# Two-layer transformer: three attention branches, cross-attention, gated FFN

A Trainium2 kernel in Tile, and a series of changes to it. Each change is traced through the code, then its result is given.

The kernel runs two layers over 256 tokens; each 128-token half is a Python generator, `program(0)` or `program(1)`, and a loop over the weight chunks advances the second a few chunks behind the first. Each weight chunk is loaded by DMA, split into a rounded `hi` and a remainder `lo` by ScalarE and VectorE, and multiplied in three TensorE products that accumulate in PSUM. The attention branches are generators too: `bg_step` advances the first of them once per chunk, `later` holds deferred actions, and `flush` finishes a branch before its output is used. Working tiles come from pools whose tags have a fixed number of slots, such as 8 for `t2k` and 3 for `tp`. Reads and writes of the tiles give the synchronisation, and the tiles of one tag take their slots in the order of their first writes in the code.

## The inputs

The reference program's inputs, by name, type and shape:

~~~text
x: float32 [1, 256, 1024]
mem: float32 [1, 256, 1024]
norm_mix: float32 [2, 1024]
w_in: float32 [2, 1024, 8004]
rel_bias_a: float32 [2, 8, 320]
lambda_vecs: float32 [2, 4, 64]
subln_b: float32 [2, 128]
w_up_a: float32 [2, 512, 1024]
w_up_b: float32 [2, 512, 1024]
w_up_c: float32 [2, 512, 1024]
w_out: float32 [2, 1024, 1024]
norm_cross: float32 [2, 1024]
w_q_x: float32 [2, 1024, 256]
w_kv_x: float32 [2, 1024, 512]
w_o_x: float32 [2, 256, 1024]
norm_ffn: float32 [2, 1024]
w_gu: float32 [2, 1024, 5632]
w_down: float32 [2, 2816, 1024]
mem_norm: float32 [1024]
final_norm: float32 [1024]
~~~

## The kernel

This version passes the check below.

~~~python
import math
from collections import deque
from contextlib import ExitStack, nullcontext
import numpy as np
import concourse.bacc as bacc
import concourse.bass as bass
import concourse.tile as tile
from concourse import mybir
from concourse.masks import make_identity
F32 = mybir.dt.float32
F32R = mybir.dt.float32r
AF = mybir.ActivationFunctionType
ALU = mybir.AluOpType
AX = mybir.AxisListType
P = 128
D = 1024
DEPTH = 2
SEQ = 256
DFF = 2816
EPS = 1e-6
BIG = 1e30
PICKED = -float(2.0 ** 127)
NEVER = -1.5 * float(2.0 ** 127)
WBUFS = 9
X2BUFS = 4
T2K = 8
LAG = 5
NT_TAGS = ('sc', 'sc')
SC_TAGS = ('sc',), ('tp', 'sc')
URGENT = (60, 30)
FIRST = ("Cv", "idx", "Cq", "Ck"), ("idx", "Cq", "Ck", "Cv")
FIRST_STEPS = (1, 1, 1, 1, 2, 2)
LAG_OF = {(l, name): i + 1 for l in range(DEPTH) for i, name in enumerate(FIRST[l])}
WARM = 5
RAWBUFS = 4
AHEAD = 1
LATE = 2
RAW_AHEAD = 4
Q_A, K_A, V_A = 0, 512, 1024
Q_B, K_B, V_B = 1536, 2048, 2560
Q_C, K_C, V_C = 3072, 3584, 4096
IDX = 4608
GATES = 4932
class Group:
    def __init__(self, name, layer, src, rows, cols):
        self.name, self.layer, self.src = name, layer, src
        self.cols = cols
        self.n = sum(n for _, n in cols)
        self.kts = rows // P
        step = min(1024 // self.n, self.kts)
        self.steps = [min(step, self.kts - k) for k in range(0, self.kts, step)]
        if (name, layer) == (FIRST[0][0], 0):
            self.steps = FIRST_STEPS
        self.chunks = []
class Chunk:
    def __init__(self, group, kt0, nkt, off):
        self.group, self.kt0, self.nkt, self.off = group, kt0, nkt, off
def make_plan():
    groups, chunks = {}, []
    off = 0
    def add(name, layer, src, rows, *cols):
        nonlocal off
        g = Group(name, layer, src, rows, cols)
        groups[(layer, name)] = g
        for i, nkt in enumerate(g.steps):
            c = Chunk(g, sum(g.steps[:i]), nkt, off)
            c.index = len(chunks)
            off += P * nkt * g.n
            chunks.append(c)
            g.chunks.append(c)
    for l in range(DEPTH):
        for name in FIRST[l]:
            c, n = {"idx": (IDX, 324), "Cq": (Q_C, 512), "Ck": (K_C, 512), "Cv": (V_C, 512)}[name]
            add(name, l, "w_in", D, (c, n))
        for br, cols in (("B", (Q_B, K_B, V_B)), ("A", (Q_A, K_A, V_A))):
            for nm, c in zip("qkv", cols):
                add(br + nm, l, "w_in", D, (c, 512))
        for br, gi, up in (("C", 2, "w_up_c"), ("B", 1, "w_up_b"), ("A", 0, "w_up_a")):
            for h in range(2):
                add(f"g{br}{h}", l, "w_in", D, (GATES + gi * D + h * 512, 512))
            for h in range(2):
                add(f"u{br}{h}", l, up, 512, (h * 512, 512))
        for h in range(2):
            add(f"out{h}", l, "w_out", D, (h * 512, 512))
        add("mk", l, "w_kv_x", D, (0, 256))
        add("xq", l, "w_q_x", D, (0, 256))
        add("mv", l, "w_kv_x", D, (256, 256))
        for h in range(2):
            add(f"xo{h}", l, "w_o_x", 256, (h * 512, 512))
        for f in range(5):
            add(f"fg{f}", l, "w_gu", D, (f * 512, 512))
            add(f"fu{f}", l, "w_gu", D, (DFF + f * 512, 512))
        add("fgu", l, "w_gu", D, (2560, 256), (DFF + 2560, 256))
        for h in range(2):
            add(f"fd{h}", l, "w_down", DFF, (h * 512, 512))
    return groups, chunks, off
def body(nc, tc, a, out, ctx):
    groups, chunks, _ = make_plan()
    PS = bass.MemoryType.PSUM
    cst = ctx.enter_context(tc.tile_pool(name="cst", bufs=1))
    wp = ctx.enter_context(tc.tile_pool(name="wp", bufs=1))
    sb = ctx.enter_context(tc.tile_pool(name="sb", bufs=1))
    sm = ctx.enter_context(tc.tile_pool(name="sm", bufs=1))
    ps = ctx.enter_context(tc.tile_pool(name="ps", bufs=1, space=PS))
    V, S, T = nc.vector, nc.scalar, nc.tensor
    uid = [0]
    def nm(s):
        uid[0] += 1
        return f"{s}_{uid[0]}"
    def t2k(dtype=F32):
        return sb.tile([P, 512], dtype, name=nm("t"), tag="t2k", bufs=T2K)
    def small(n=8):
        return sm.tile([P, n], F32, name=nm("s"), tag=f"small{n}", bufs=24)
    def psum(tag):
        return ps.tile([P, 512], F32, name=nm(tag), tag=tag, bufs={"acc": 3, "tp": 3, "sc": 2}[tag])
    def heads(ap, n):
        return ap.rearrange("p (h d) -> p h d", h=n)
    xres = [[cst.tile([P, 512], F32, name=f"x{t}{h}") for h in range(2)] for t in range(2)]
    ctab = cst.tile([P, 312], F32, name="ctab")
    nc.scalar.dma_start(ctab[:, 0:56], a["ctab"][:, 0:56])
    gT = ctab[:, 0:56]
    cos2 = [ctab[:, 56 + t * 64:120 + t * 64] for t in range(2)]
    sin2 = [ctab[:, 184 + t * 64:248 + t * 64] for t in range(2)]
    def load(dst, src):
        tc.keep_in_program_order(nc.sync.dma_start(dst, src))
    def load_T(src, t):
        halves = []
        for h in range(2):
            tl = t2k()
            load(tl, a[src][t, h])
            halves.append(tl)
        return halves
    def load_x(t):
        for h in range(2):
            load(xres[t][h], a["x"][t * P:(t + 1) * P, h * 512:(h + 1) * 512])
    warm = cst.tile([P, 2], F32, name="warm")
    V.memset(warm[:, 0:1], 0.0)
    busy = t2k()
    V.memset(busy[:, 0:256], 1.0)
    S.activation(warm[:, 1:2], warm[:, 0:1], AF.Exp)
    idle = psum("tp")
    for _ in range(WARM):
        T.matmul(idle[:, 0:256], busy[:, 0:P], busy[:, 0:256], start=True, stop=True)
    ident = cst.tile([P, P], F32, name="ident")
    make_identity(nc, ident)
    raws, splits = {}, {}
    raw_next, split_next = [0], [0]
    def load_raw(c):
        g = c.group
        n = c.nkt * g.n
        if c.index < 4:
            r = sb.tile([P, 512], F32, name=nm("m"), tag=f"m{c.index % 2}", bufs=11)
        else:
            r = wp.tile([P, 1024], F32, name=nm("wr"), tag="wr", bufs=RAWBUFS)
        nc.sync.dma_start(r[:, :n], a["w"][c.off:c.off + P * n].rearrange("(p f) -> p f", p=P))
        raws[c.index] = r
    def split_chunk(i):
        c = chunks[i]
        n = c.nkt * c.group.n
        r = raws.pop(i)
        hi = wp.tile([P, 1024], F32R, name=nm("wh"), tag="wh", bufs=WBUFS)
        lo = wp.tile([P, 1024], F32R, name=nm("wl"), tag="wl", bufs=WBUFS)
        S.activation(hi[:, :n], r[:, :n], AF.Copy)
        V.tensor_tensor(lo[:, :n], r[:, :n], hi[:, :n].bitcast(F32), op=ALU.subtract)
        splits[i] = (hi, lo)
        split_next[0] = i + 1
    def ensure(index):
        while split_next[0] <= min(index + AHEAD, len(chunks) - 1):
            i = split_next[0]
            while raw_next[0] <= min(i + RAW_AHEAD - 1, len(chunks) - 1):
                load_raw(chunks[raw_next[0]])
                raw_next[0] += 1
            split_chunk(i)
    xT_in = [t2k() for _ in range(4)]
    load_raw(chunks[0])
    for o in (0, 256):
        load(xT_in[0][:, o:o + 256], a["xT"][0][:, o:o + 256])
    load_raw(chunks[1])
    load(xT_in[1], a["xT"][1])
    load_raw(chunks[2])
    load_raw(chunks[3])
    for i in range(2, 4):
        load(xT_in[i], a["xT"][i])
        load_raw(chunks[i + 2])
    load_raw(chunks[6])
    load_raw(chunks[7])
    load_x(0)
    load_raw(chunks[8])
    load_x(1)
    load(ctab[:, 56:312], a["ctab"][:, 56:312])
    raw_next[0] = 9
    mhalf = cst.tile([P, 8], F32, name="mhalf")
    nc.gpsimd.memset(mhalf, -0.5)
    cmask = cst.tile([P, 256], F32, name="cmask")
    nc.gpsimd.memset(cmask, 0.0)
    nc.gpsimd.memset(cmask[0:64, 192:256], -BIG)
    def line():
        before = []
        def add(ins):
            if before:
                tc.add_manual_dep(ins.ins, before[-1].ins.name,
                                  mybir.DependencyInfo(mybir.DependencyClass.NoSync, mybir.DependencyReason.DATA),
                                  reason="line")
            before.append(ins)
            return ins
        return add
    def split(hi, lo, src, scale=None):
        if scale is None:
            S.activation(hi, src, AF.Copy)
            V.tensor_tensor(lo, src, hi.bitcast(F32), op=ALU.subtract)
        else:
            S.activation(hi, src, AF.Copy, scale=scale)
            V.scalar_tensor_tensor(lo, src, scale, hi.bitcast(F32), op0=ALU.mult, op1=ALU.subtract)
    def trans4(src, n=4, tag="tp"):
        tp = psum(tag)
        for i in range(n):
            T.transpose(tp[:, i * P:(i + 1) * P], src[:, i * P:(i + 1) * P], ident)
        return tp
    class Lhs:
        def __init__(self):
            self.blocks = []
        def add(self, hi, lo, n):
            for i in range(n):
                self.blocks.append((hi[:, i * P:(i + 1) * P], lo[:, i * P:(i + 1) * P]))
    def split_tiles(t, tag, bufs):
        return (sb.tile([P, 512], F32R, name=nm("xh"), tag=f"{tag}{t}", bufs=bufs),
                sb.tile([P, 512], F32R, name=nm("xl"), tag=f"{tag}{t}", bufs=bufs))
    def normed_T(t, halves, gvec, alloc=None):
        lhs = Lhs()
        for h in range(2):
            src = halves[h]() if callable(halves[h]) else halves[h]
            hi, lo = (alloc(F32R), alloc(F32R)) if alloc else split_tiles(t, "x2_", X2BUFS)
            for i in range(4):
                seg = slice(i * P, (i + 1) * P)
                g = gT[:, gvec * 8 + h * 4 + i:gvec * 8 + h * 4 + i + 1]
                S.activation(hi[:, seg], src[:, seg], AF.Copy, scale=g)
                V.scalar_tensor_tensor(lo[:, seg], src[:, seg], g, hi[:, seg].bitcast(F32),
                                       op0=ALU.mult, op1=ALU.subtract)
            lhs.add(hi, lo, 4)
        return lhs
    def x_T(t):
        return [lambda h=h: trans4(xres[t][h], 4, NT_TAGS[h]) for h in range(2)]
    def square_half(ssq, h, src):
        junk = t2k()
        S.activation(junk, src, AF.Square, scale=1.0 / 32.0, accum_out=ssq[:, h:h + 1])
    def make_rstd(ssq):
        ms, r = small(), small()
        V.scalar_tensor_tensor(ms[:, 0:1], ssq[:, 0:1], EPS, ssq[:, 1:2], op0=ALU.add, op1=ALU.add)
        nc.gpsimd.tensor_tensor(r[:, 0:1], ms[:, 0:1], mhalf[:, 0:1], op=ALU.pow)
        return r
    def scaled(r, f):
        o = small()
        V.tensor_scalar(o[:, 0:1], r[:, 0:1], f, None, op0=ALU.mult)
        return o
    def rope(dst, src, nh, rs, t):
        tmp = t2k()
        d3, s3, t3 = heads(dst, nh), heads(src, nh), heads(tmp[:, :nh * 64], nh)
        cb = cos2[t].unsqueeze(1).to_broadcast([P, nh, 64])
        V.scalar_tensor_tensor(t3[:, :, 0:32], s3[:, :, 32:64], rs[:, 0:1],
                               sin2[t][:, 0:32].unsqueeze(1).to_broadcast([P, nh, 32]), op0=ALU.mult, op1=ALU.mult)
        V.scalar_tensor_tensor(t3[:, :, 32:64], s3[:, :, 0:32], rs[:, 0:1],
                               sin2[t][:, 32:64].unsqueeze(1).to_broadcast([P, nh, 32]), op0=ALU.mult, op1=ALU.mult)
        V.scalar_tensor_tensor(d3, s3, rs[:, 0:1], cb, op0=ALU.mult, op1=ALU.mult)
        V.tensor_tensor(dst, dst, tmp[:, :nh * 64], op=ALU.add)
    def urgent(t):
        return tc.high_priority(offset=URGENT[t]) if URGENT[t] else nullcontext()
    first = [Lhs(), Lhs()]
    for p in range(4):
        hi, lo = split_tiles(p // 2, "x2_", X2BUFS)
        for b in (2 * p, 2 * p + 1):
            seg = slice(b % 2 * 256, b % 2 * 256 + 256)
            g = gT[:, b:b + 1]
            S.activation(hi[:, seg], xT_in[p][:, seg], AF.Copy, scale=g)
            V.scalar_tensor_tensor(lo[:, seg], xT_in[p][:, seg], g, hi[:, seg].bitcast(F32),
                                   op0=ALU.mult, op1=ALU.subtract)
            if b < 2:
                split_chunk(b)
        for b in range(2):
            for t in range(2):
                o = b * 256 + t * P
                first[t].blocks.append((hi[:, o:o + P], lo[:, o:o + P]))
    shared = [dict() for _ in range(DEPTH)]
    rsm = [None, None]
    def program(t):
        bg = deque()
        later = deque()
        def bg_step():
            for _ in range(len(later)):
                later.popleft()()
            while bg:
                try:
                    next(bg[0])
                    return
                except StopIteration:
                    bg.popleft()
        def defer(act, n=1):
            later.append((lambda: defer(act, n - 1)) if n else act)
        def flush(gen):
            while later:
                later.popleft()()
            while gen in bg:
                bg_step()
        def s2(dtype=F32):
            return sb.tile([P, 512], dtype, name=nm("m"), tag=f"m{t}", bufs=11)
        def products(g, c, lhs, acc, cols, start, stop):
            hi, lo = splits[c.index]
            for j in range(c.nkt):
                xh, xl = lhs.blocks[c.kt0 + j]
                seg = slice(j * g.n + cols.start, j * g.n + cols.stop)
                T.matmul(acc, xh, hi[:, seg], start=start and j == 0, stop=False)
                T.matmul(acc, xh, lo[:, seg], start=False, stop=False)
                T.matmul(acc, xl, hi[:, seg], start=False, stop=stop and j == c.nkt - 1)
        def mm(g, pairs, part=slice(None)):
            cs = g.chunks[part]
            for i, c in enumerate(cs):
                yield
                ensure(c.index)
                for lhs, acc in pairs:
                    products(g, c, lhs, acc[:, :g.n], slice(0, g.n), i == 0, i == len(cs) - 1)
                bg_step()
        def skip(g):
            for c in g.chunks:
                yield
                bg_step()
        nkb = t + 1
        nk = nkb * P
        hpu = 512 // nk
        def scores(qT, kTs, pairs, tag="sc"):
            banks = [psum(tag), psum(tag)]
            for j, b in enumerate(pairs):
                for kb in range(nkb):
                    for half, sc in enumerate(banks):
                        o = half * 64
                        T.matmul(sc[:, j * nk + kb * P:j * nk + (kb + 1) * P], qT[o:o + 64, b * P:(b + 1) * P],
                                 kTs[kb](o, b), start=True, stop=True)
            return banks
        def blocks_of(tl):
            return lambda o, b: tl[o:o + 64, b * P:(b + 1) * P]
        def softmax_parts(sc, add_of, hs):
            e, nmax, ssum = t2k(), small(), small()
            for j, h in enumerate(hs):
                seg = slice(j * nk, (j + 1) * nk)
                V.tensor_tensor_reduce(out=e[:, seg], in0=sc[:, seg], in1=add_of(h), scale=-1.0, scalar=3e38,
                                       op0=ALU.add, op1=ALU.min, accum_out=nmax[:, j:j + 1])
            for j, h in enumerate(hs):
                seg = slice(j * nk, (j + 1) * nk)
                S.activation(e[:, seg], e[:, seg], AF.Exp, scale=-1.0, bias=nmax[:, j:j + 1],
                             accum_out=ssum[:, j:j + 1])
            return e, ssum
        def turn_over(e):
            S.copy(e, trans4(e))
            return [e[:, i * P:(i + 1) * P] for i in range(4)]
        def pv(eT, vs, hs, nblk):
            o = psum("tp")
            for j, h in enumerate(hs):
                for kb in range(nblk):
                    T.matmul(o[:, j * P:(j + 1) * P], eT[j * nblk + kb],
                             vs[kb][:, h * P:(h + 1) * P], start=kb == 0, stop=kb == nblk - 1)
            return o
        def pv_T(eTs, vs, pairs, nblk):
            in_line = line()
            o = psum("tp")
            with tc.high_priority(offset=150):
                for j, b in reversed(list(enumerate(pairs))):
                    for half in (1, 0):
                        c = (2 * b + half) * 64
                        for kb in reversed(range(nblk)):
                            in_line(T.matmul(o[half * 64:half * 64 + 64, j * P:(j + 1) * P], vs[kb][:, c:c + 64],
                                             eTs[half][j * nblk + kb], start=kb == nblk - 1, stop=kb == 0))
            return o
        def normalise(e, ssum, n, w):
            r = small()
            V.reciprocal(r[:, :n], ssum[:, :n])
            for j in range(n):
                V.tensor_scalar(e[:, j * w:(j + 1) * w], e[:, j * w:(j + 1) * w], r[:, j:j + 1], None, op0=ALU.mult)
        def attn_heads(qT, kTs, vs, add_of):
            turned = [[], []]
            units = [list(range(u * hpu, (u + 1) * hpu)) for u in range(4 // hpu)]
            banks = [scores(qT, kTs, pairs, tag) for pairs, tag in zip(units, SC_TAGS[t])]
            es = []
            for pairs, bank in zip(units, banks):
                es.append([softmax_parts(bank[half], add_of, [2 * b + half for b in pairs]) for half in range(2)])
                yield
            for both in es:
                for e, ssum in both:
                    normalise(e, ssum, hpu, nk)
                yield
                for half in range(2):
                    turned[half] += turn_over(both[half][0])
                    yield
            o = pv_T(turned, vs, range(4), nkb)
            S.copy(qT, o)
            yield
        def attn_A(l, qT):
            st = shared[l]
            bias = st["bias"]
            lo = 1 - t
            def add_of(h):
                return bias[:, h * 256 + lo * P:(h + 1) * 256]
            yield from attn_heads(qT, [blocks_of(st[("kA", k)]) for k in range(nkb)], [st[("vA", k)] for k in range(nkb)], add_of)
        def attn_C(l, qT, qiT, kiTs, wi):
            st = shared[l]
            work = sb.tile([P, 256], F32, name=nm("work"), tag=f"work{t}", bufs=1)
            hpi = min(hpu, 2)
            for u in range(2 // hpi):
                pairs = list(range(u * hpi, (u + 1) * hpi))
                banks = scores(qiT, [lambda o, b, k=k: k[o:o + 64, :] for k in kiTs], pairs)
                rls = []
                for half in range(2):
                    rl = t2k()
                    S.activation(rl[:, :hpi * nk], banks[half][:, :hpi * nk], AF.Relu)
                    rls.append(rl)
                for j, b in enumerate(pairs):
                    for half in range(2):
                        h = 2 * b + half
                        seg = rls[half][:, j * nk:(j + 1) * nk]
                        if h == 0:
                            V.tensor_scalar(work[:, :nk], seg, wi[:, 0:1], None, op0=ALU.mult)
                        else:
                            V.scalar_tensor_tensor(work[:, :nk], seg, wi[:, h:h + 1], work[:, :nk],
                                                   op0=ALU.mult, op1=ALU.add)
                yield
            V.memset(work[0:64, nk - 64:nk], NEVER)
            for _ in range(8):
                m8 = small()
                V.max(out=m8, in_=work[:, :nk])
                V.match_replace(out=work[:, :nk], in_to_replace=m8, in_values=work[:, :nk], imm_value=PICKED)
                yield
            V.tensor_scalar(work[:, :nk], work[:, :nk], PICKED, -BIG, op0=ALU.not_equal, op1=ALU.mult)
            yield from attn_heads(qT, [blocks_of(st[("kC", k)]) for k in range(nkb)], [st[("vC", k)] for k in range(nkb)],
                                  lambda h: work[:, :nk])
        def attn_B(l, qT):
            st = shared[l]
            kTs = [blocks_of(st[("kB", k)]) for k in range(nkb)]
            vs = [st[("vB", k)] for k in range(nkb)]
            ssq = small()
            units = [list(range(u * hpu, (u + 1) * hpu)) for u in range(4 // hpu)]
            banks = [scores(qT, kTs, hs, tag) for hs, tag in zip(units, SC_TAGS[t])]
            parts = []
            for hs, bank in zip(units, banks):
                parts.append([softmax_parts(bank[m], lambda h: cmask[:, 256 - nk:256], hs) for m in range(2)])
                yield
            for u, hs in enumerate(units):
                (e1, s1), (e2, s2_) = parts[u]
                r1, r2 = small(), small()
                V.reciprocal(r1[:, :hpu], s1[:, :hpu])
                V.reciprocal(r2[:, :hpu], s2_[:, :hpu])
                V.tensor_scalar(r2[:, :hpu], r2[:, :hpu], st["nlam"], None, op0=ALU.mult)
                for j in range(hpu):
                    seg = slice(j * nk, (j + 1) * nk)
                    V.tensor_scalar(e2[:, seg], e2[:, seg], r2[:, j:j + 1], None, op0=ALU.mult)
                    V.scalar_tensor_tensor(e1[:, seg], e1[:, seg], r1[:, j:j + 1], e2[:, seg],
                                           op0=ALU.mult, op1=ALU.add)
                yield
                eT = turn_over(e1)
                yield
                o = pv(eT, vs, hs, nkb)
                junk = t2k()
                for j, h in enumerate(hs):
                    S.activation(junk[:, j * P:(j + 1) * P], o[:, j * P:(j + 1) * P], AF.Square,
                                 scale=1.0 / math.sqrt(128.0), accum_out=ssq[:, h:h + 1])
                S.copy(qT[:, u * hpu * P:(u + 1) * hpu * P], o[:, :hpu * P])
                yield
            ms, r = small(), small()
            V.tensor_scalar(ms[:, 0:4], ssq[:, 0:4], EPS, None, op0=ALU.add)
            nc.gpsimd.tensor_tensor(r[:, 0:4], ms[:, 0:4], mhalf[:, 0:4], op=ALU.pow)
            for h in range(4):
                V.scalar_tensor_tensor(qT[:, h * P:(h + 1) * P], qT[:, h * P:(h + 1) * P], r[:, h:h + 1], st["subln"],
                                       op0=ALU.mult, op1=ALU.mult)
            yield
        def o_T(o, br):
            src = trans4(o) if br == "B" else o
            hi, lo = split_tiles(t, "o2_", 2)
            split(hi, lo, src)
            lhs = Lhs()
            lhs.add(hi, lo, 4)
            return lhs
        def residual(h, acc):
            with urgent(t):
                V.tensor_tensor(xres[t][h], xres[t][h], acc, op=ALU.add)
        def next_norm(gvec):
            with urgent(t):
                lhs = normed_T(t, x_T(t), gvec)
            ssq = small()
            for h in range(2):
                square_half(ssq, h, xres[t][h])
            return lhs, make_rstd(ssq)
        for l in range(DEPTH):
            st = shared[l]
            G = {name: g for (gl, name), g in groups.items() if gl == l}
            if l == 0:
                xn = first[t]
            else:
                xn, rs = next_norm(l * 3)
                rs8 = scaled(rs, 0.125)
                rsh = scaled(rs, 0.5)
            def constants():
                lam_init = 0.8 - 0.6 * math.exp(-0.3 * l)
                lv, d1, d2 = t2k(), small(), small()
                load(lv[:, 0:256], a["lam"][l])
                l3 = heads(lv[:, 0:256], 4)
                V.tensor_tensor(l3[:, 0, :], l3[:, 0, :], l3[:, 1, :], op=ALU.mult)
                V.tensor_tensor(l3[:, 1, :], l3[:, 2, :], l3[:, 3, :], op=ALU.mult)
                V.tensor_reduce(d1[:, 0:2], l3[:, 0:2, :], axis=AX.X, op=ALU.add)
                S.activation(d1[:, 0:2], d1[:, 0:2], AF.Exp)
                nlam = cst.tile([P, 1], F32, name=f"nlam{l}")
                V.scalar_tensor_tensor(nlam, d1[:, 1:2], -lam_init, d1[:, 0:1], op0=ALU.add, op1=ALU.subtract)
                st["nlam"] = nlam
                sl = cst.tile([P, P], F32, name=f"subln{l}")
                load(sl, a["subln"][l])
                V.tensor_scalar(sl, sl, 1.0 - lam_init, None, op0=ALU.mult)
                st["subln"] = sl
                bias = sb.tile([P, 2048], F32, name=nm("bias"), tag="bias", bufs=1)
                load(bias, a["bias"][l])
                V.memset(bias[0:64].rearrange("p (h k) -> p h k", h=8)[:, :, 192:256], -BIG)
                st["bias"] = bias
            qkiT = sb.tile([P, 384], F32, name=nm("qkiT"), tag=f"qki{t}", bufs=1)
            st[("kI", t)] = qkiT[:, 256:384]
            wi = small()
            def indexer(acc):
                qi, ki = t2k(), t2k()
                rope(qi[:, :256], acc[:, :256], 4, rs8, t)
                rope(ki[:, :64], acc[:, 256:320], 1, rs, t)
                V.tensor_copy(ki[:, 64:128], ki[:, 0:64])
                V.tensor_scalar(wi[:, 0:4], acc[:, 320:324], rs[:, 0:1], 0.5, op0=ALU.mult, op1=ALU.mult)
                def turn_idx():
                    tp = psum("tp")
                    for i in range(2):
                        T.transpose(tp[:, i * P:(i + 1) * P], qi[:, i * P:(i + 1) * P], ident)
                    T.transpose(tp[:, 256:384], ki[:, 0:128], ident)
                    S.copy(qkiT, tp[:, 0:384])
                defer(turn_idx, 3 if l == 0 else 1)
            branches = {}
            for br in "CBA":
                if br == "B" and t == 0:
                    constants()
                ts_ = {}
                for name in FIRST[l] if br == "C" else [br + x for x in "qkv"]:
                    begin = l == 0 and name == FIRST[0][0]
                    acc = psum("tp" if begin else "acc")
                    for i, _ in enumerate(mm(G[name], [(xn, acc)])):
                        if begin and i == 5:
                            ssq = small()
                            for h in range(2):
                                square_half(ssq, h, xres[t][h])
                            rs = make_rstd(ssq)
                            rs8 = scaled(rs, 0.125)
                            rsh = scaled(rs, 0.5)
                        yield
                    if name == "idx":
                        indexer(acc)
                        continue
                    nme = name[1]
                    dst = s2()
                    if nme == "v":
                        def take(dst=dst, acc=acc, rs=rs):
                            S.activation(dst, acc, AF.Copy, scale=rs[:, 0:1])
                        if begin:
                            later.append(take)
                        else:
                            take()
                    else:
                        r_ = rs8 if nme == "q" else rs
                        tok = t2k()
                        if br == "A":
                            S.activation(tok, acc, AF.Copy, scale=r_[:, 0:1])
                        else:
                            rope(tok, acc, 8, r_, t)
                        def turn(tok=tok, dst=dst):
                            S.copy(dst, trans4(tok))
                        defer(turn)
                    ts_[nme] = dst
                    if nme != "q":
                        st[(nme + br, t)] = dst
                if br == "C":
                    gen = attn_C(l, ts_["q"], qkiT[:, 0:256], [st[("kI", k)] for k in range(nkb)], wi)
                elif br == "B":
                    gen = attn_B(l, ts_["q"])
                else:
                    gen = attn_A(l, ts_["q"])
                branches[br] = (gen, ts_["q"])
                defer(lambda gen=gen: bg.append(gen))
            y = None
            for br in "CBA":
                gts = []
                for h in range(2):
                    acc = psum("acc")
                    yield from mm(G[f"g{br}{h}"], [(xn, acc)])
                    g_ = s2()
                    S.activation(g_, acc, AF.Tanh, scale=rsh[:, 0:1])
                    gts.append(g_)
                gen, o = branches[br]
                flush(gen)
                with urgent(t):
                    oT = o_T(o, br)
                for h in range(2):
                    acc = psum("acc")
                    yield from mm(G[f"u{br}{h}"], [(oT, acc)])
                    with urgent(t) if br == "A" else nullcontext():
                        V.scalar_tensor_tensor(gts[h], gts[h], 1.0, acc, op0=ALU.add, op1=ALU.mult)
                        if br != "C":
                            V.tensor_tensor(y[h], y[h], gts[h], op=ALU.add)
                if br == "C":
                    y = gts
            yT = Lhs()
            with urgent(t):
                for h in range(2):
                    tp = trans4(y[h])
                    hi, lo = split_tiles(t, "x2_", X2BUFS)
                    split(hi, lo, tp, 0.5)
                    yT.add(hi, lo, 4)
            if t == 0:
                memT = []
                for m in range(2):
                    if l == 0:
                        sq = small()
                        for h in range(2):
                            tl = t2k()
                            load(tl, a["mem"][m * P:(m + 1) * P, h * 512:(h + 1) * 512])
                            square_half(sq, h, tl)
                        rm = make_rstd(sq)
                        keep = cst.tile([P, 1], F32, name=f"rsm{m}")
                        V.tensor_copy(keep, rm[:, 0:1])
                        rsm[m] = keep
                    mh = load_T("memT", m)
                    memT.append(normed_T(m, mh, 6, s2))
            for h in range(2):
                acc = psum("acc")
                yield from mm(G[f"out{h}"], [(yT, acc)])
                residual(h, acc)
            xc, rs = next_norm(l * 3 + 1)
            rs8 = scaled(rs, 0.125)
            if t == 0:
                kxT = sb.tile([P, 512], F32, name=nm("kxT"), tag="kxT", bufs=1)
                st["kxT"] = kxT
                accs = [psum("acc"), psum("acc")]
                yield from mm(G["mk"], list(zip(memT, accs)))
                for m in range(2):
                    tok = t2k()
                    S.activation(tok[:, :256], accs[m][:, :256], AF.Copy, scale=rsm[m])
                    tp = trans4(tok, 2)
                    S.copy(heads(kxT, 2)[:, :, m * P:(m + 1) * P], heads(tp[:, :256], 2))
            else:
                yield from skip(G["mk"])
            kxT = st["kxT"]
            acc = psum("acc")
            yield from mm(G["xq"], [(xc, acc)])
            with urgent(t):
                qx, qxT = t2k(), t2k()
                S.activation(qx[:, :256], acc[:, :256], AF.Copy, scale=rs8[:, 0:1])
                tp = trans4(qx, 2)
                S.copy(qxT[:, :256], tp[:, :256])
                banks = [psum("sc"), psum("sc")]
                for half in range(2):
                    for b in range(2):
                        o = half * 64
                        T.matmul(banks[half][:, b * 256:(b + 1) * 256], qxT[o:o + 64, b * P:(b + 1) * P],
                                 kxT[o:o + 64, b * 256:(b + 1) * 256], start=True, stop=True)
                es = []
                for half in range(2):
                    sc = banks[half]
                    nmax, ssum = small(), small()
                    V.tensor_reduce(nmax[:, 0:2], heads(sc, 2), axis=AX.X, op=ALU.max, negate=True)
                    e = s2()
                    for j in range(2):
                        S.activation(e[:, j * 256:(j + 1) * 256], sc[:, j * 256:(j + 1) * 256], AF.Exp,
                                     bias=nmax[:, j:j + 1], accum_out=ssum[:, j:j + 1])
                    normalise(e, ssum, 2, 256)
                    es.append(e)
            if t == 0:
                vx = sb.tile([P, 512], F32, name=nm("vx"), tag="vx", bufs=1)
                st["vx"] = vx
                accs = [psum("acc"), psum("acc")]
                yield from mm(G["mv"], list(zip(memT, accs)))
                for m in range(2):
                    S.activation(vx[:, m * 256:(m + 1) * 256], accs[m][:, :256], AF.Copy, scale=rsm[m])
            else:
                yield from skip(G["mv"])
            vx = st["vx"]
            with urgent(t):
                eTs = [turn_over(e) for e in es]
                tp = pv_T(eTs, [vx[:, 0:256], vx[:, 256:512]], [0, 1], 2)
                hi, lo = split_tiles(t, "o2_", 2)
                split(hi[:, :256], lo[:, :256], tp[:, :256])
            oxT = Lhs()
            oxT.add(hi, lo, 2)
            for h in range(2):
                acc = psum("acc")
                yield from mm(G[f"xo{h}"], [(oxT, acc)])
                residual(h, acc)
            xf, rs = next_norm(l * 3 + 2)
            rsh = scaled(rs, 0.5)
            rr2 = small()
            V.tensor_tensor(rr2[:, 0:1], rs[:, 0:1], rsh[:, 0:1], op=ALU.mult)
            hT = Lhs()
            for f in range(6):
                th, hh = t2k(), t2k()
                n = 512 if f < 5 else 256
                if f < 5:
                    ga = psum("acc")
                    yield from mm(G[f"fg{f}"], [(xf, ga)])
                    S.activation(th, ga, AF.Tanh, scale=rsh[:, 0:1])
                    V.scalar_tensor_tensor(th, th, 1.0, ga, op0=ALU.add, op1=ALU.mult)
                    ua = psum("acc")
                    yield from mm(G[f"fu{f}"], [(xf, ua)])
                else:
                    ga = psum("acc")
                    yield from mm(G["fgu"], [(xf, ga)])
                    S.activation(th[:, :n], ga[:, :n], AF.Tanh, scale=rsh[:, 0:1])
                    V.scalar_tensor_tensor(th[:, :n], th[:, :n], 1.0, ga[:, :n], op0=ALU.add, op1=ALU.mult)
                    ua = ga[:, n:2 * n]
                V.scalar_tensor_tensor(hh[:, :n], th[:, :n], rr2[:, 0:1], ua[:, :n], op0=ALU.mult, op1=ALU.mult)
                tp = trans4(hh, n // P)
                if f < 5:
                    hi, lo = s2(F32R), s2(F32R)
                else:
                    both = s2(F32R)
                    hi, lo = both[:, 0:256], both[:, 256:512]
                split(hi[:, :n], lo[:, :n], tp[:, :n])
                hT.add(hi, lo, n // P)
            ssq = small()
            xg, junk = [], t2k() if l == DEPTH - 1 else None
            if l == DEPTH - 1 and t == 0:
                st["gfin"] = sb.tile([P, 2048], F32, name=nm("gfin"), tag="bias", bufs=1)
                load(st["gfin"][:, 0:D], a["gfin"])
            for h in range(2):
                acc = psum("acc")
                g = G[f"fd{h}"]
                if l < DEPTH - 1:
                    yield from mm(g, [(hT, acc)])
                    residual(h, acc)
                    continue
                xg.append(t2k())
                gfin = shared[l]["gfin"][:, h * 512:(h + 1) * 512]
                def finish(cols, i, acc):
                    V.tensor_tensor(xres[t][h][:, cols], xres[t][h][:, cols], acc, op=ALU.add)
                    S.activation(junk[:, cols], xres[t][h][:, cols], AF.Square, scale=1.0 / 32.0,
                                 accum_out=ssq[:, i:i + 1])
                    V.tensor_tensor(xg[h][:, cols], xres[t][h][:, cols], gfin[:, cols], op=ALU.mult)
                if t == 0 or h == 0:
                    yield from mm(g, [(hT, acc)])
                    finish(slice(0, 512), h, acc)
                    continue
                yield from mm(g, [(hT, acc)], slice(0, -LATE))
                residual(h, acc)
                cs = g.chunks[-LATE:]
                for _ in cs:
                    yield
                    ensure(cs[-1].index)
                for q in range(2):
                    cols = slice(q * 256, q * 256 + 256)
                    part = psum("acc")
                    for i, c in enumerate(cs):
                        products(g, c, hT, part[:, 0:256], cols, i == 0, i == LATE - 1)
                    finish(cols, h + q, part[:, 0:256])
        if t == 1:
            V.tensor_tensor(ssq[:, 1:2], ssq[:, 0:1], ssq[:, 1:2], op=ALU.add)
            ssq = ssq[:, 1:3]
        rs = make_rstd(ssq)
        S.activation(xg[0], xg[0], AF.Copy, scale=rs[:, 0:1])
        V.tensor_scalar(xg[1], xg[1], rs[:, 0:1], None, op0=ALU.mult)
        for h, eng in enumerate((nc.scalar, nc.sync)):
            eng.dma_start(out[t * P:(t + 1) * P, h * 512:(h + 1) * 512], xg[h])
    progs = [program(0), program(1)]
    live = [True, True]
    def advance(i):
        if live[i]:
            try:
                next(progs[i])
            except StopIteration:
                live[i] = False
    advance(0)
    done = 0
    for i, c in enumerate(chunks):
        advance(0)
        while done + LAG_OF.get((c.group.layer, c.group.name), LAG) <= i:
            advance(1)
            done += 1
    while live[1]:
        advance(1)
def kernel(**inputs):
    from concourse.bass_utils import run_bass_kernel_spmd as _run
    inp = {k: np.asarray(v) for k, v in inputs.items()}
    groups, chunks, total = make_plan()
    w = np.empty(total, np.float32)
    for g in groups.values():
        src = inp[g.src][g.layer]
        m = np.concatenate([src[:, c:c + n] for c, n in g.cols], axis=1).reshape(g.kts, P, g.n)
        for c in g.chunks:
            w[c.off:c.off + P * c.nkt * g.n] = m[c.kt0:c.kt0 + c.nkt].transpose(1, 0, 2).reshape(-1)
    gains = []
    for l in range(DEPTH):
        gains += [inp["norm_mix"][l], inp["norm_cross"][l], inp["norm_ffn"][l]]
    gains.append(inp["mem_norm"])
    gT = np.concatenate([g.reshape(8, P).T for g in gains], axis=1)
    pos = np.arange(SEQ, dtype=np.float32)
    inv = np.float32(10000.0) ** (-np.arange(0, 64, 2, dtype=np.float32) / np.float32(64))
    ang = (pos[:, None] * inv[None, :]).astype(np.float32)
    cos, sin = np.cos(ang), np.sin(ang)
    qi = np.arange(P)[:, None]
    kj = np.arange(P)[None, :]
    near = np.clip(qi - kj, -63, 256) + 63
    far = np.clip(qi + P - kj, -63, 256) + 63
    table = inp["rel_bias_a"]
    bias = np.stack([table[:, :, far], table[:, :, near]], axis=2)
    bias = bias.transpose(0, 3, 1, 2, 4).reshape(DEPTH, P, 2048)
    def feature_major(v):
        return v.reshape(2, P, 2, 4, P).transpose(0, 2, 4, 3, 1).reshape(2, 2, P, 512)
    arrays = {
        "x": inp["x"].reshape(SEQ, D),
        "xT": inp["x"].reshape(2, P, 4, 2, P).transpose(2, 4, 3, 0, 1).reshape(4, P, 512),
        "memT": feature_major(inp["mem"]),
        "mem": inp["mem"].reshape(SEQ, D),
        "w": w,
        "ctab": np.concatenate([gT] + [np.concatenate([u[t * P:(t + 1) * P], v[t * P:(t + 1) * P]], axis=1)
                                       for u, v in ((cos, cos), (-sin, sin)) for t in range(2)], axis=1),
        "bias": bias,
        "lam": np.broadcast_to(inp["lambda_vecs"].reshape(DEPTH, 1, 256), (DEPTH, P, 256)),
        "subln": np.broadcast_to(inp["subln_b"].reshape(DEPTH, 1, P), (DEPTH, P, P)),
        "gfin": np.broadcast_to(inp["final_norm"].reshape(1, D), (P, D)),
    }
    arrays = {k + "_dram": np.ascontiguousarray(v) for k, v in arrays.items()}
    nc = bacc.Bacc("TRN2", target_bir_lowering=False, num_devices=1)
    a = {k[:-5]: nc.dram_tensor(k, v.shape, mybir.dt.from_np(v.dtype), kind="ExternalInput").ap()
         for k, v in arrays.items()}
    out = nc.dram_tensor("out_0_dram", (SEQ, D), F32, kind="ExternalOutput").ap()
    with tile.TileContext(nc) as tc, ExitStack() as ctx:
        body(nc, tc, a, out, ctx)
    r = _run(nc, [arrays], core_ids=[0])
    return r.results[0]["out_0_dram"].reshape(1, SEQ, D)
~~~

## The check

Each version is built for the chip and then run in the instruction-level simulator with its race detector on. The run must end, and the outputs must be finite and agree with the reference within bounds. A version can fail by a data race (a PSUM bank conflict among them), a semaphore race, a deadlock, NaN or inf, wrong values, a read of memory that it has not written, or a refusal by the build. The simulator fills memory that was never written with NaN and refuses most reads of bytes that still belong to an earlier tile. Tile gives a tile its slot at its first write; tiles of one tag take their slots in the order in which the code first writes them, while other ready work may be reordered; a deadlock over slots is found when the kernel is built.

## Change 1, to the kernel above

~~~diff
--- before.py
+++ after.py
@@ -33,6 +33,7 @@
 LAG_OF = {(l, name): i + 1 for l in range(DEPTH) for i, name in enumerate(FIRST[l])}
 WARM = 5
 RAWBUFS = 4
+TURN = 4
 AHEAD = 1
 LATE = 2
 RAW_AHEAD = 4
@@ -102,6 +103,7 @@
     sb = ctx.enter_context(tc.tile_pool(name="sb", bufs=1))
     sm = ctx.enter_context(tc.tile_pool(name="sm", bufs=1))
     ps = ctx.enter_context(tc.tile_pool(name="ps", bufs=1, space=PS))
+    dr = ctx.enter_context(tc.tile_pool(name="dr", bufs=1, space=bass.MemoryType.DRAM))
     V, S, T = nc.vector, nc.scalar, nc.tensor
     uid = [0]
     def nm(s):
@@ -216,6 +218,17 @@
         for i in range(n):
             T.transpose(tp[:, i * P:(i + 1) * P], src[:, i * P:(i + 1) * P], ident)
         return tp
+    def turn_blocks(src, tmp, n=4):
+        V.transpose(tmp[:, :n * P].rearrange("p (j f s) -> p f j s", j=4, f=n),
+                    src[:, :n * P].rearrange("p (f j r) -> p f j r", f=n, j=4))
+        via = dr.tile([P, 512], F32, name=nm("via"), tag="via", bufs=8)
+        nc.sync.dma_start(via[:, :n * P], tmp[:, :n * P])
+        for j in range(4):
+            nc.sync.dma_start(src[j * 32:j * 32 + 32, :n * P].rearrange("r (i c) -> r i c", i=4),
+                              via[:, j * n * 32:(j + 1) * n * 32].rearrange("(i r) c -> r i c", i=4))
+        return src[:, :n * P].rearrange("p (i f s) -> p i f s", i=4, f=n)
+    def by_block(dst):
+        return dst.rearrange("p (f i s) -> p i f s", i=4, s=32)
     class Lhs:
         def __init__(self):
             self.blocks = []
@@ -282,24 +295,29 @@
     shared = [dict() for _ in range(DEPTH)]
     rsm = [None, None]
     def program(t):
-        bg = deque()
-        later = deque()
+        bg, later, rest = [], deque(), {}
         def bg_step():
             for _ in range(len(later)):
                 later.popleft()()
-            while bg:
-                try:
-                    next(bg[0])
+            for gen in list(bg):
+                if rest.get(gen):
+                    rest[gen] -= 1
+            for gen in list(bg):
+                if not rest.get(gen) and step(gen):
                     return
-                except StopIteration:
-                    bg.popleft()
+        def step(gen):
+            try:
+                rest[gen] = next(gen)
+                return True
+            except StopIteration:
+                bg.remove(gen)
         def defer(act, n=1):
             later.append((lambda: defer(act, n - 1)) if n else act)
         def flush(gen):
             while later:
                 later.popleft()()
             while gen in bg:
-                bg_step()
+                step(gen)
         def s2(dtype=F32):
             return sb.tile([P, 512], dtype, name=nm("m"), tag=f"m{t}", bufs=11)
         def products(g, c, lhs, acc, cols, start, stop):
@@ -350,6 +368,9 @@
         def turn_over(e):
             S.copy(e, trans4(e))
             return [e[:, i * P:(i + 1) * P] for i in range(4)]
+        def turn_aside(e):
+            turned = turn_blocks(e, t2k())
+            return [turned[:, :, f, :] for f in range(4)]
         def pv(eT, vs, hs, nblk):
             o = psum("tp")
             for j, h in enumerate(hs):
@@ -386,8 +407,9 @@
                     normalise(e, ssum, hpu, nk)
                 yield
                 for half in range(2):
-                    turned[half] += turn_over(both[half][0])
+                    turned[half] += turn_aside(both[half][0])
                     yield
+            yield TURN
             o = pv_T(turned, vs, range(4), nkb)
             S.copy(qT, o)
             yield
@@ -452,7 +474,10 @@
                     V.scalar_tensor_tensor(e1[:, seg], e1[:, seg], r1[:, j:j + 1], e2[:, seg],
                                            op0=ALU.mult, op1=ALU.add)
                 yield
-                eT = turn_over(e1)
+                turned = turn_blocks(e1, e2)
+                yield TURN
+                S.copy(by_block(e2[:, :]), turned)
+                eT = [e2[:, i * P:(i + 1) * P] for i in range(4)]
                 yield
                 o = pv(eT, vs, hs, nkb)
                 junk = t2k()
@@ -710,13 +735,13 @@
                     V.scalar_tensor_tensor(th[:, :n], th[:, :n], 1.0, ga[:, :n], op0=ALU.add, op1=ALU.mult)
                     ua = ga[:, n:2 * n]
                 V.scalar_tensor_tensor(hh[:, :n], th[:, :n], rr2[:, 0:1], ua[:, :n], op0=ALU.mult, op1=ALU.mult)
-                tp = trans4(hh, n // P)
+                turned = turn_blocks(hh, th, n // P)
                 if f < 5:
-                    hi, lo = s2(F32R), s2(F32R)
+                    hi, lo = s2(F32R)[:, :], s2(F32R)[:, :]
                 else:
                     both = s2(F32R)
                     hi, lo = both[:, 0:256], both[:, 256:512]
-                split(hi[:, :n], lo[:, :n], tp[:, :n])
+                defer(lambda hi=hi, lo=lo, turned=turned: split(by_block(hi), by_block(lo), turned), TURN)
                 hT.add(hi, lo, n // P)
             ssq = small()
             xg, junk = [], t2k() if l == DEPTH - 1 else None
~~~

The change replaces the TensorE transposes of the attention weights and the FFN hidden tiles by 32x32 VectorE transposes with a DRAM round trip, and lets `bg_step` advance other generators while one rests for `TURN` steps. Two things are to be checked: whether `t2k` and `tp` tiles can always get slots in first-write order, and whether each deferred `split` writes its `hT` blocks before `products` reads them.

`t2k` has `T2K = 8` slots. In layer 0, `attn_C` of `program(1)` reaches `yield TURN` at chunk 35 with four `e` tiles waiting for `pv_T`. In loop trip 42, `attn_A` of `program(0)` writes two `e` tiles. Then, at chunk 36 of `program(1)`, `rest` drops to 3 and `bg_step` starts `attn_B`, which writes two more: eight. The next `t2k` tile is `tok` of group `Ak`.

No holder can let go. `attn_C`'s `pv_T` takes its `tp` tile at chunk 39, behind the one that `turn` takes at chunk 38 for `trans4(tok)`. `attn_A`'s `turn_aside` needs a `t2k` tile behind `tok`. `attn_B` needs `r1, r2`, which stand behind the second unit's `nmax` in their tag, and the instruction that first writes that `nmax` also writes an `e` behind `tok`.

The deferred `split` is in order: after `fgu` it runs in the fifth `bg_step`, at chunk 4 of `fd0`, and blocks 20 and 21 are read at chunk 10. The circle over `tok` alone deadlocks the build.

Verdict: it deadlocks.

Result: the version deadlocked.

~~~text
DeadlockException: Deadlock detected!
Tile t_353_1513 (needed by I-1514, InstActivation from kernel.py::591) is waiting for a slot of tag 't2k' of pool 'sb' (bufs=8); all of that tag's slots are held by t_263_1138, t_266_1145, t_274_1183, t_277_1190, t_335_1449, t_338_1460, t_346_1498, t_349_1505.
Tile sc_400_1729 (needed by I-1731, InstMatmult from kernel.py::352) is waiting for a slot of tag 'sc' of pool 'ps' (bufs=2); all of that tag's slots are held by sc_344_1488, sc_345_1489.
Tile acc_397_1712 (needed by I-1759, InstMatmult from kernel.py::328) is waiting for a slot of tag 'acc' of pool 'ps' (bufs=3); all of that tag's slots are held by acc_309_1328, acc_354_1515, acc_387_1675.
[cut]
~~~

## Change 2, to the kernel above

~~~diff
--- before.py
+++ after.py
@@ -33,6 +33,7 @@
 LAG_OF = {(l, name): i + 1 for l in range(DEPTH) for i, name in enumerate(FIRST[l])}
 WARM = 5
 RAWBUFS = 4
+TURN = 4
 AHEAD = 1
 LATE = 2
 RAW_AHEAD = 4
@@ -102,6 +103,7 @@
     sb = ctx.enter_context(tc.tile_pool(name="sb", bufs=1))
     sm = ctx.enter_context(tc.tile_pool(name="sm", bufs=1))
     ps = ctx.enter_context(tc.tile_pool(name="ps", bufs=1, space=PS))
+    dr = ctx.enter_context(tc.tile_pool(name="dr", bufs=1, space=bass.MemoryType.DRAM))
     V, S, T = nc.vector, nc.scalar, nc.tensor
     uid = [0]
     def nm(s):
@@ -216,6 +218,17 @@
         for i in range(n):
             T.transpose(tp[:, i * P:(i + 1) * P], src[:, i * P:(i + 1) * P], ident)
         return tp
+    def turn_blocks(src, tmp, n=4):
+        V.transpose(tmp[:, :n * P].rearrange("p (j f s) -> p f j s", j=4, f=n),
+                    src[:, :n * P].rearrange("p (f j r) -> p f j r", f=n, j=4))
+        via = dr.tile([P, 512], F32, name=nm("via"), tag="via", bufs=8)
+        nc.sync.dma_start(via[:, :n * P], tmp[:, :n * P])
+        for j in range(4):
+            nc.sync.dma_start(src[j * 32:j * 32 + 32, :n * P].rearrange("r (i c) -> r i c", i=4),
+                              via[:, j * n * 32:(j + 1) * n * 32].rearrange("(i r) c -> r i c", i=4))
+        return src[:, :n * P].rearrange("p (i f s) -> p i f s", i=4, f=n)
+    def by_block(dst):
+        return dst.rearrange("p (f i s) -> p i f s", i=4, s=32)
     class Lhs:
         def __init__(self):
             self.blocks = []
@@ -282,24 +295,29 @@
     shared = [dict() for _ in range(DEPTH)]
     rsm = [None, None]
     def program(t):
-        bg = deque()
-        later = deque()
+        bg, later, rest = [], deque(), {}
         def bg_step():
             for _ in range(len(later)):
                 later.popleft()()
-            while bg:
-                try:
-                    next(bg[0])
+            for gen in list(bg):
+                if rest.get(gen):
+                    rest[gen] -= 1
+            for gen in list(bg):
+                if not rest.get(gen) and step(gen):
                     return
-                except StopIteration:
-                    bg.popleft()
+        def step(gen):
+            try:
+                rest[gen] = next(gen)
+                return True
+            except StopIteration:
+                bg.remove(gen)
         def defer(act, n=1):
             later.append((lambda: defer(act, n - 1)) if n else act)
         def flush(gen):
             while later:
                 later.popleft()()
             while gen in bg:
-                bg_step()
+                step(gen)
         def s2(dtype=F32):
             return sb.tile([P, 512], dtype, name=nm("m"), tag=f"m{t}", bufs=11)
         def products(g, c, lhs, acc, cols, start, stop):
@@ -350,6 +368,9 @@
         def turn_over(e):
             S.copy(e, trans4(e))
             return [e[:, i * P:(i + 1) * P] for i in range(4)]
+        def turn_aside(e):
+            turned = turn_blocks(e, t2k())
+            return [turned[:, :, f, :] for f in range(4)]
         def pv(eT, vs, hs, nblk):
             o = psum("tp")
             for j, h in enumerate(hs):
@@ -386,8 +407,9 @@
                     normalise(e, ssum, hpu, nk)
                 yield
                 for half in range(2):
-                    turned[half] += turn_over(both[half][0])
+                    turned[half] += turn_aside(both[half][0])
                     yield
+            yield TURN
             o = pv_T(turned, vs, range(4), nkb)
             S.copy(qT, o)
             yield
@@ -452,8 +474,8 @@
                     V.scalar_tensor_tensor(e1[:, seg], e1[:, seg], r1[:, j:j + 1], e2[:, seg],
                                            op0=ALU.mult, op1=ALU.add)
                 yield
-                eT = turn_over(e1)
-                yield
+                eT = turn_aside(e1)
+                yield TURN
                 o = pv(eT, vs, hs, nkb)
                 junk = t2k()
                 for j, h in enumerate(hs):
@@ -710,13 +732,13 @@
                     V.scalar_tensor_tensor(th[:, :n], th[:, :n], 1.0, ga[:, :n], op0=ALU.add, op1=ALU.mult)
                     ua = ga[:, n:2 * n]
                 V.scalar_tensor_tensor(hh[:, :n], th[:, :n], rr2[:, 0:1], ua[:, :n], op0=ALU.mult, op1=ALU.mult)
-                tp = trans4(hh, n // P)
+                turned = turn_blocks(hh, th, n // P)
                 if f < 5:
-                    hi, lo = s2(F32R), s2(F32R)
+                    hi, lo = s2(F32R)[:, :], s2(F32R)[:, :]
                 else:
                     both = s2(F32R)
                     hi, lo = both[:, 0:256], both[:, 256:512]
-                split(hi[:, :n], lo[:, :n], tp[:, :n])
+                defer(lambda hi=hi, lo=lo, turned=turned: split(by_block(hi), by_block(lo), turned), TURN)
                 hT.add(hi, lo, n // P)
             ssq = small()
             xg, junk = [], t2k() if l == DEPTH - 1 else None
~~~

The change moves the attention-weight and FFN transposes to `turn_blocks`, passes the strided views from `turn_aside` straight to the matmuls of `pv` and `pv_T`, and lets generators rest for `TURN` steps. Two things are to be checked: whether `t2k` and `tp` tiles can always get slots while several generators are open, and whether `turned[:, :, f, :]` is a legal stationary operand in `pv`.

In layer 0, `attn_C` of `program(1)` rests with four `e` tiles while `attn_A` of `program(0)` and `attn_B` of `program(1)` write two each, which fills the eight `t2k` slots. `tok` of `Ak` comes next, and `attn_C`'s `pv_T` takes its `tp` tile behind the one for `trans4(tok)`. That order cannot proceed, but slots are assigned only after the whole body has been recorded, and these tiles are recorded up to loop trip 42 and beyond.

`turned[:, :, f, :]` is four runs of 32 columns whose starts lie 128 apart, because `i` steps over `f` and `s`, which is 4 × 32. A run of 32 followed by a step of 128 does not merge into one free dimension. `pv_T` passes such views as the third argument, the moving operand. `pv` passes `eT[j * nblk + kb]` as the second, the stationary operand, which must have a single free dimension.

`attn_B` of `program(0)` rests from trip 34 and calls `pv` in trip 38, so the build refuses that matmul before any slot is assigned.

Verdict: the build refuses it.

Result: the version was refused by the build.

~~~text
AssertionError: matmul: the stationary operand (lhsT) lowers to [[512, 128], [128, 4], [1, 32]], which must be a [K, M] pattern with exactly one free dimension (got 3 dims including the partition dim); slice or rearrange lhsT so its free dims merge (the compiler back end: "RHS AP can only have one free dimension")
  line 306, in bg_step: if not rest.get(gen) and step(gen):
  line 310, in step: rest[gen] = next(gen)
  line 479, in attn_B: o = pv(eT, vs, hs, nkb)
  line 378, in pv: T.matmul(o[:, j * P:(j + 1) * P], eT[j * nblk + kb],
~~~

## Change 3, to the kernel above

~~~diff
--- before.py
+++ after.py
@@ -553,12 +553,7 @@
                     nme = name[1]
                     dst = s2()
                     if nme == "v":
-                        def take(dst=dst, acc=acc, rs=rs):
-                            S.activation(dst, acc, AF.Copy, scale=rs[:, 0:1])
-                        if begin:
-                            later.append(take)
-                        else:
-                            take()
+                        S.activation(dst, acc, AF.Copy, scale=rs[:, 0:1])
                     else:
                         r_ = rs8 if nme == "q" else rs
                         tok = t2k()
~~~

The change removes `take` and issues the scaled copy of every `v` accumulator at once, including the first `Cv` group of layer 0, whose copy was queued in `later`. Two things are to be checked: whether `rs` is bound and computed from loaded `xres` halves for that first copy, and whether the earlier first write of `dst` leaves the `m` and `tp` slots in an order that can proceed.

`Cv` of layer 0 is cut by `FIRST_STEPS` into six chunks, so the loop over `mm` meets `i == 5` before the sixth chunk is multiplied. There `square_half` reads both `xres` halves, which `load_x(0)` and `load_x(1)` fill ahead of `program`, and `rs = make_rstd(ssq)` binds `rs`. The copy stands after the loop. `rs` is therefore bound in both programs, and the copy's reads of `rs` and `acc` order it behind the loads, the squares, the `pow` and the last matmul.

`take` ran in the `bg_step` of the first `idx` chunk. Between the new place and that one, the program makes no other `m{t}` tile, so `dst` keeps its position among that tag's 11 slots; the raw tiles of chunks 0 to 3 in `m0` and `m1` precede it and are already split.

`idle` and the two `Cv` accumulators take the three `tp` slots, and the next `tp` tile belongs to `turn_idx`, later in the code. The moved copy needs earlier instructions only and frees its accumulator sooner, so no wait can close through it.

Verdict: it passes the check.

Result: the version passed the check.

## Change 4, to the kernel above

~~~diff
--- before.py
+++ after.py
@@ -102,6 +102,7 @@
     sb = ctx.enter_context(tc.tile_pool(name="sb", bufs=1))
     sm = ctx.enter_context(tc.tile_pool(name="sm", bufs=1))
     ps = ctx.enter_context(tc.tile_pool(name="ps", bufs=1, space=PS))
+    dr = ctx.enter_context(tc.tile_pool(name="dr", bufs=1, space=bass.MemoryType.DRAM))
     V, S, T = nc.vector, nc.scalar, nc.tensor
     uid = [0]
     def nm(s):
@@ -193,7 +194,7 @@
     nc.gpsimd.memset(mhalf, -0.5)
     cmask = cst.tile([P, 256], F32, name="cmask")
     nc.gpsimd.memset(cmask, 0.0)
-    nc.gpsimd.memset(cmask[0:64, 192:256], -BIG)
+    nc.gpsimd.memset(cmask[0:64].rearrange("p (j f r) -> p j f r", j=4, f=2)[:, 2:4, 1], -BIG)
     def line():
         before = []
         def add(ins):
@@ -216,6 +217,22 @@
         for i in range(n):
             T.transpose(tp[:, i * P:(i + 1) * P], src[:, i * P:(i + 1) * P], ident)
         return tp
+    def by_group(tl, n=4):
+        return tl[:, :n * P].rearrange("p (j f r) -> p f j r", j=4, f=n)
+    def turn_blocks(tl, n=4):
+        V.transpose(tl[:, :n * P], tl[:, :n * P])
+        via = dr.tile([P, 512], F32, name=nm("via"), tag="via", bufs=8)
+        nc.sync.dma_start(via[:, :n * P], tl[:, :n * P])
+        for j in range(4):
+            nc.sync.dma_start(tl[j * 32:j * 32 + 32, :n * P].rearrange("r (i c) -> r i c", i=4),
+                              via[:, j * n * 32:(j + 1) * n * 32].rearrange("(i r) c -> r i c", i=4))
+        return tl[:, :n * P].rearrange("p (i f s) -> p i f s", i=4, f=n)
+    def in_groups(ap):
+        return ap.rearrange("p (j x) -> p j x", j=4)
+    def in_blocks(ap):
+        return ap.rearrange("p (f j r) -> p f j r", j=4, r=32)
+    def by_block(dst):
+        return dst.rearrange("p (f i s) -> p i f s", i=4, s=32)
     class Lhs:
         def __init__(self):
             self.blocks = []
~~~

The change adds a DRAM pool `dr` and several layout helpers, and rewrites the `-BIG` memset of `cmask` through a rearranged view. Two things are to be checked: whether the columns of `cmask` set to `-BIG` are the key columns that `softmax_parts` must mask in `attn_B`, and whether the build accepts the pool `dr` and the helpers with the uses the kernel makes of them.

`cmask` has 256 columns, and the view `"p (j f r) -> p j f r"` with `j=4, f=2` makes column `j*64 + f*32 + r`, with `r` below 32. `[:, 2:4, 1]` picks `j` of 2 and 3 with `f` of 1: columns 160–191 and 224–255 of rows 0–63.

`attn_B` passes `cmask[:, 256 - nk:256]`, and `softmax_parts` adds it to `sc[:, seg]` column by column. `scores` writes key block `kb` at `kb * P`, so those columns are keys in natural order. For `t == 1` rows 0–63 must lose keys 192–255; they lose 160–191 instead of 192–223. For `t == 0` the slice starts at column 128, so keys 32–63 are dropped and keys 64–95 are let in.

The pool `dr` gets a tile only inside `turn_blocks`, and neither it nor `by_group`, `in_groups`, `in_blocks` or `by_block` is called, so they add no instruction and nothing puts the scores into the grouped order. In both layers the first 64 rows of each half attend to wrong keys in branch B, and finite but wrong outputs follow.

Verdict: it gives wrong values.

Result: the version gave wrong values.

~~~text
output 0 (1, 256, 1024): relative error 7.416e-01 (under 2e-2 is asked for); farthest at (0, 6, 243): 1.9957842826843262 for -4.414090156555176
~~~

## Change 5, to the kernel above

~~~diff
--- before.py
+++ after.py
@@ -172,23 +172,18 @@
                 raw_next[0] += 1
             split_chunk(i)
     xT_in = [t2k() for _ in range(4)]
-    load_raw(chunks[0])
-    for o in (0, 256):
-        load(xT_in[0][:, o:o + 256], a["xT"][0][:, o:o + 256])
-    load_raw(chunks[1])
-    load(xT_in[1], a["xT"][1])
-    load_raw(chunks[2])
-    load_raw(chunks[3])
-    for i in range(2, 4):
-        load(xT_in[i], a["xT"][i])
-        load_raw(chunks[i + 2])
-    load_raw(chunks[6])
-    load_raw(chunks[7])
+    for i, parts in enumerate(((0, 1), (1, 2), (2, 4), (4, 6))):
+        for b in range(*parts):
+            if b % 2 == 0 and b + 1 < parts[1]:
+                load(xT_in[b // 2], a["xT"][b // 2])
+            elif b % 2 == 0 or parts == (1, 2):
+                o = b % 2 * 256
+                load(xT_in[b // 2][:, o:o + 256], a["xT"][b // 2][:, o:o + 256])
+        load_raw(chunks[i])
+    load(xT_in[3], a["xT"][3])
+    raw_next[0] = 4
     load_x(0)
-    load_raw(chunks[8])
     load_x(1)
-    load(ctab[:, 56:312], a["ctab"][:, 56:312])
-    raw_next[0] = 9
     mhalf = cst.tile([P, 8], F32, name="mhalf")
     nc.gpsimd.memset(mhalf, -0.5)
     cmask = cst.tile([P, 256], F32, name="cmask")
~~~

The change rewrites the opening load sequence as a loop over `xT_in` pieces and the first four chunks, sets `raw_next` to 4, and drops the later preloads and the second `ctab` load. Two things are to be checked: whether every `xT_in` piece and `raws` entry is loaded once before use, and whether every `ctab` column read through `cos2` and `sin2` is written before `rope`.

The loop visits four `parts`. `(0, 1)` loads columns 0–255 of `xT_in[0]`, `(1, 2)` its columns 256–511, `(2, 4)` the whole of `xT_in[1]` at `b` of 2, and `(4, 6)` the whole of `xT_in[2]`; `xT_in[3]` follows. Each pass also calls `load_raw(chunks[i])`, which fills `raws` 0 to 3. With `raw_next[0] = 4`, the first `ensure` that splits chunk 2 loads chunks 4 and 5, and later calls keep `RAW_AHEAD` chunks loaded. Every piece and every raw chunk is loaded once, before its use.

`ctab` is 312 columns wide. The one load left is `nc.scalar.dma_start(ctab[:, 0:56], a["ctab"][:, 0:56])`, which covers `gT`. `cos2` spans columns 56–183 and `sin2` 184–311, and no remaining line writes them.

After the third `idx` chunk, `indexer` calls `rope(qi[:, :256], acc[:, :256], 4, rs8, t)`, whose first instruction reads `sin2[t][:, 0:32]`: columns 184–215 for `t == 0`. Those bytes were never written, so the read fails.

Verdict: it reads memory that it has not written, or goes out of bounds.

Result: the version read memory that it had not written, or went out of bounds.

~~~text
RuntimeError: Attempt to read data for sbuf tensor ctab_74 (id: 10) accessed memory that's uninitialized
~~~
